# A change to a kernel

A Trainium2 kernel in raw Bass. Each change is traced through the code before it is run; then its result is given, and at the end why.

## The inputs

From the reference program:

~~~python
D_MODEL = 1024
BATCH = 1
SEQ = 256
DEPTH = 4
N_MIXERS = 3
N_RET_LAYERS = (DEPTH + 2) // 3
N_CONV_LAYERS = (DEPTH + 1) // 3
N_ATTN_LAYERS = DEPTH // 3
RET_QK_DIM = 256
RET_HEADS = D_MODEL // RET_QK_DIM
RET_V_DIM = 2 * RET_QK_DIM
RET_CHUNK = 128
RET_ROPE_BASE = 10000.0
RET_QK_WIDTH = RET_HEADS * RET_QK_DIM
RET_V_WIDTH = RET_HEADS * RET_V_DIM
RET_IN_WIDTH = 2 * RET_QK_WIDTH + 2 * RET_V_WIDTH
CONV_WIDTH = 31
CONV_PAD = (CONV_WIDTH - 1) // 2
ATTN_HEAD_DIM = 64
ATTN_HEADS = D_MODEL // ATTN_HEAD_DIM
DILATION_GROUPS = ((128, 1), (512, 4), (2048, 16))
N_ATTN_GROUPS = len(DILATION_GROUPS)
ATTN_IN_WIDTH = N_ATTN_GROUPS * 3 * ATTN_HEADS * ATTN_HEAD_DIM
ROPE_THETA = 500000.0
ROT_DIM = ATTN_HEAD_DIM // 4
FFN_HIDDEN = -(-8 * D_MODEL // (3 * 256)) * 256
RMS_EPS = 1e-6
LN_EPS = 1e-5
MASK_VALUE = -1e30
DEPTH_2 = 2
N_META = 16
EPS = 1e-6
A_HEADS = 4
A_WIDTH = D_MODEL
A_HEAD_DIM = A_WIDTH // A_HEADS
A_CHUNK = 64
B_WIDTH = D_MODEL
B_BLOCKS = 8
def setup_inputs(seed=0):
    out = dict(first_inputs(seed))
    for name, value in second_inputs(seed + 1).items():
        if name != "x":
            out[name + "_2"] = value
    return out
def setup_inputs(seed=0):
    import zlib
    import numpy as np
    out = dict(_drawn_inputs(seed))
    spreads = {}
    factors = {'mlstm_norm_2': 4.501,
     'lru_conv_b_2': 8.0,
     'lru_b_r_2': 200.0,
     'lru_b_i_2': 64.0,
     'c_lambda_2': 8.0,
     'c_subln_2': 20.739,
     'norm_mlp_2': 2.836,
     'lru_w_r_2': 3.277}
    for name, (base, spread) in spreads.items():
        noise = np.random.default_rng([zlib.crc32(name.encode()), seed]).standard_normal(out[name].shape)
        drawn = base * np.exp(spread * noise) if base else spread * noise
        out[name] = __import__('jax').numpy.asarray(drawn.astype(out[name].dtype))
    for name, factor in factors.items():
        out[name] = (out[name] * factor).astype(out[name].dtype)
    return out
~~~

## The kernel

This version passes the check below. Parts that the changes do not touch are left out, as marked.

~~~python
from contextlib import ExitStack
import math
import concourse.bass as bass
from concourse import mybir
import numpy as np
F32 = mybir.dt.float32
F32R = mybir.dt.float32r
ALU = mybir.AluOpType
ACT = mybir.ActivationFunctionType
AX = mybir.AxisListType.X
P = 128
D = 1024
DC = D // P
S1 = 256
META = 16
# ... lines 16 to 24 left out
MOST_PE_TAPS = max(PE_TAPS)
# ... lines 26 to 29 left out
AB_IN = 6 * DC
LRU_TAPS, LRU_C = 4, 8.0
C_HEADS, C_QK = 8, 64
# ... lines 33 to 42 left out
SLOTS = 4
SUB = 4
SUBS = 4
CUT_TILE = 2
SLOT_TILES = 11
# ... lines 48 to 50 left out
    def __init__(self, name, units, tiles=8, upo=1, pairs=False, body=0):
        self.name, self.units, self.tiles, self.upo, self.pairs = name, units, tiles, upo, pairs
# ... lines 53 to 74 left out
    loads, split = [0] * SLOTS, [0] * SLOTS
    for ph, after in zip(seq, seq[1:] + [None]):
        ph.out0, ph.pair0, ph.sub0, ph.after = out, pair, sub, after
        ph.chunkwise = ph.name.startswith(("ffn_in", "ret_qk", "att_in", "conv_"))
# ... lines 79 to 150 left out
def att_out_parts():
    tiles = [(o, pair) for o in (0, 1) for pair in range(4)] + [(o, pair) for o in (0, 1) for pair in range(4, 7)]
# ... lines 153 to 172 left out
def build(nc, dram, out, const_at):
    at_a, at_b, at_c = const_at
    phases = plan()
    ph = {x.name: x for x in phases}
    with ExitStack() as ctx:
# ... lines 178 to 183 left out
        raw = [sb(f"weights{s}", [P, SLOT_TILES, P]) for s in range(SLOTS)]
# ... lines 185 to 217 left out
        proj2 = chunks(arena, 0, AB_IN, S2)
# ... lines 219 to 225 left out
        part = chunks(arena, 20544, 2, S2)
# ... lines 227 to 246 left out
        rms_eps, ln_eps, one = const("rms_eps"), const("ln_eps"), const("one")
        x_loaded = sem("x_loaded")
        params_loaded = sem("params_loaded")
        consts_loaded = sem("consts_loaded")
# ... lines 251 to 253 left out
        weights_loaded = [sem(f"weights{s}_loaded") for s in range(SLOTS)]
# ... lines 255 to 263 left out
        out_evacuated = sem("out_evacuated")
# ... lines 265 to 275 left out
        dve_chain = sem("dve_chain")
# ... lines 277 to 286 left out
        def evacuated(phase, n=None):
# ... lines 288 to 362 left out
        c_pt, c_pt_tail = region(c_raw, 17 * S2, 3 * P), region(c_raw, 17 * S2 + 3 * P, 2 * META)
# ... lines 364 to 369 left out
        lam_s = chunks(arena, 64 * S2, 1, 2 * C_QK + 8)[:, 0, :]
# ... lines 371 to 384 left out
        prepared = sem("swaps_cleared_then_gate_weights_split")
        att_rounded, c_scaled, c_rounded = sem("att_rounded"), sem("c_output_scaled"), sem("c_output_rounded")
        c_sem = sems("c_", "lam_in lam_exp swapped roped v_turned v_ready scores_ready max_ready p_ready "
# ... lines 388 to 395 left out
        block = ctx.enter_context(nc.Block())
# ... lines 397 to 415 stand in the diff
                        sp.wait_ge(split_ready, i * (phase.slots * phase.sps) + (phase.sub0 + (s - phase.slots + 1) * phase.sps))
                        load(phase, s, i * phase.slots + s)
            for c in range(0, DC, 2):
                sp.wait_ge(final_ready, c + 2)
                sp.dma_start(out[:, c:c + 2, :], y[:, c:c + 2, META:S2]).then_inc(out_stored, 16)
            sp.wait_ge(out_stored, 16 * DC // 2)
        @block.gpsimd
        def _(pool):
            def diff_attention_swaps():
                phase, roped, swapped = ph["c_in"], c_sem["roped"], c_sem["swapped"]
                half = 8
                pool.wait_ge(out_evacuated, evacuated(phase, 1))
                nc.gpsimd.memset(c_t, 0.0).then_inc(prepared, 1)
                pool.wait_ge(prepared, 3)
                for i in range(1, C_HEADS + 1):
                    pool.wait_ge(out_evacuated, evacuated(phase, 2 if i == 1 else i * phase.body - 2))
                    if i > 1:
                        pool.wait_ge(roped, i - 1)
# ... lines 434 to 436 left out
            def attention_swaps():
# ... lines 438 to 440 left out
                nc.gpsimd.memset(att_t, 0.0).then_inc(prepared, 1)
                pool.wait_ge(prepared, 1)
# ... lines 443 to 454 left out
            pool.dma_start(h[:, :, 0:META], dram["meta"]).then_inc(meta_loaded, 16)
            pool.dma_start(w_gates[:, :, :], dram["ab_gates"]).then_inc(meta_loaded, 16)
            pool.wait_ge(split_ready, DC)
            pool.dma_start(cb[:, 0:sum(n for _, n in at_b.values())], dram["const_b"]).then_inc(meta_loaded, 16)
            attention_swaps()
            pool.wait_ge(x_ready, 2 * DEPTH * DC)
            pool.dma_start(cb[:, 0:sum(n for _, n in at_c.values())], dram["const_c"]).then_inc(consts2_loaded, 16)
            pool.dma_start(w_r, dram["lru_w_r"]).then_inc(consts2_loaded, 16)
            pool.dma_start(w_i, dram["lru_w_i"]).then_inc(consts2_loaded, 16)
            diff_attention_swaps()
        @block.tensor
        def _(pe):
# ... lines 467 to 512 left out
            def dense_outputs(phase, src, n, ready, begin=0, cut_unit=None):
                banks = SLOTS if phase.upo == 1 else 2
                dense(phase, src, n, out_evacuated, FREE_BANKS + phase.out0 - banks + 1, ready, begin, cut_unit)
# ... lines 516 to 525 left out
            def post_sum(k, n, phase=None):
                chunks_added = DC if phase is None else DC - 1
                pe.wait_ge(y_added, FREE_SQUARES + DC * post_index(k) + chunks_added)
                last = nc.tensor.matmul(PS[:, 4, 0:n], mean, ssum[:, 0:n], start=True, stop=phase is None)
                if phase is not None:
# ... lines 531 to 549 left out
            def ret_queries(phase, layer, src, ready):
                first_units(phase, src, ready)
# ... lines 552 to 558 stand in the diff
                pe.wait_ge(rstd_ready, 4 * layer + 1)
                multiply(phase, 1, 3, PS[:, 3, 0:S1], src)
# ... lines 561 to 586 left out
            def retention(j, layer):
# ... lines 588 to 590 left out
                def weigh(hd, half):
# ... lines 592 to 607 left out
                def part_output(sub, o, quarter, cut=False):
                    pe.wait_ge(split_ready, phase.sub0 + sub + 1)
                    for k in range(SUB):
                        pe.wait_ge(R["split"], ret_split(j, SUB * quarter + k))
# ... lines 612 to 813 left out
            def gates_and_branch(src, ready):
                phase = ph["ab_xb"]
                pe.wait_ge(prepared, 2)
                pe.wait_ge(out_evacuated, evacuated(phase, 1 - SLOTS))
                for k in range(DC):
# ... lines 819 to 822 left out
                    if k % SUB == 0:
                        pe.wait_ge(split_ready, phase.sub0 + k // SUB + 1)
# ... lines 825 to 832 left out
            def mlstm(src):
# ... lines 834 to 875 left out
                tiles = ((8, 9, 10, 11), (12, 13, 14, 15), (0, 1, 2, 3), (4, 5), (6, 7))
# ... lines 877 to 934 left out
            def diff_attention(src, ready):
                A = c_sem
# ... lines 937 to 1073 left out
                                  lambda k: (ret_sem["split"], ret_split(j, k)), 1)
# ... lines 1075 to 1077 left out
                                lambda k: (conv_sem["split"], k + 1), lambda u: PS[:, u, 0:S1], 3)
# ... lines 1079 to 1109 left out
        def _(act):
# ... lines 1111 to 1114 left out
                act.wait_ge(act_chain, chain[0])
            def split_part(phase, i, u, j):
# ... lines 1117 to 1123 stand in the diff
                if not isinstance(i, int) or i * (phase.body * phase.sps) + free > 0:
                    act.wait_ge(sub_multiplied, i * (phase.body * phase.sps) + free)
                nc.scalar.activation(w_hi[phase.ring(sub)][:, 0:n, :], raw[slot][:, j * SUB:j * SUB + n, :], ACT.Copy)\
                    .then_inc(hi_ready, 1)
            def split(phase, i, u):
                for j in range(phase.sps):
                    split_part(phase, i, u, j)
            def first_parts(phase, begin, end):
                for sub in range(begin, end):
                    split_part(phase, 0, sub // 2, sub % 2)
            def stream(phase, unit, begin=0):
                turns = phase.units // phase.body
                with act.Fori(begin, turns - 1) as i:
# ... lines 1137 to 1139 left out
                for u in range(phase.body):
                    if u + 1 < phase.body:
                        split(phase, turns - 1, u + 1)
                    elif phase.after and not phase.after.chunkwise:
                        split(phase.after, 0, 0)
                    if phase.after and phase.after.chunkwise and u >= phase.body - 2:
# ... lines 1146 to 1154 left out
            def evacuate_values(j, phase):
                groups = phase.body // 4
                def decay(hd):
                    act.wait_ge(ret_sem["exponent_ready"], 4 * j + hd + 1)
                    nc.scalar.activation(ret_decay[:, hd, :], ret_exp[:, hd, :], ACT.Exp).then_inc(ret_sem["decay_ready"], 1)
# ... lines 1160 to 1182 left out
            def evacuate_y(k, phase, bias=None, ahead=False):
                banks = SLOTS if phase.upo == 1 else 2
                per = phase.body // phase.upo
                def unit(i, u, first_bank=0):
# ... lines 1187 to 1190 left out
                    extra = {} if bias is None else {"bias": param(bias, 0, DC)[:, bass.ds(i * per + o, 1)]}
                    if ahead and isinstance(i, int) and i == 0:
# ... lines 1193 to 1197 left out
                    nc.scalar.activation(y[:, i * per + o, 0:S1], acc, ACT.Copy if bias is None else ACT.Identity, **extra)\
# ... lines 1199 to 1207 left out
            def stream_ahead(phase, unit):
# ... lines 1209 to 1212 left out
                unit(0, 2)
# ... lines 1214 to 1227 stand in the diff
                unit(1, 3)
            def stream_late(phase, unit, ahead=False):
                turns = phase.units // phase.body
                def turn(i, first, last=False):
                    for u in range(phase.body):
                        if u + 1 < phase.body or not last:
                            split(phase, i, u + 1)
                        elif phase.after:
# ... lines 1236 to 1238 left out
                        elif not first:
# ... lines 1240 to 1249 left out
            def square_h(k, phase, scaled_by=None, number=0, ahead=False):
                per = phase.body // phase.upo
                n = COLUMNS2[k >= 19]
                def unit(i, u):
# ... lines 1254 to 1268 left out
                    if k == 20:
                        nc.scalar.activation(y[:, i * per + o, META:S2], h[:, i * per + o, META:S2], ACT.Copy,
# ... lines 1271 to 1275 left out
            def rms(n, power=-0.5, eps=True, bank=4):
                step(nc.scalar.activation(lnv[:, 0:n], PS[:, bank, 0:n], ACT.Ln, **({"bias": rms_eps} if eps else {})))
                nc.scalar.activation(rstd[:, 0:n], lnv[:, 0:n], ACT.Exp, scale=power).then_inc(rstd_ready, 1)
# ... lines 1279 to 1294 left out
            def split_residual(k, phase, residues=False):
# ... lines 1296 to 1304 left out
                    nc.scalar.activation(hi, value, ACT.Copy, scale=param("norm_w", col + c)).then_inc(xh_ready, 1)
# ... lines 1306 to 1314 stand in the diff
                    return
# ... lines 1316 to 1323 left out
            def evacuate_queries(phase, layer):
# ... lines 1325 to 1333 left out
                    unit(0, u, 4)
# ... lines 1335 to 1341 stand in the diff
                split(phase, 2, 0)
                unit(1, 2)
                unit(1, 3)
                if layer == 0:
                    step(nc.scalar.activation(lg, param("decay", 0, 16), ACT.Exp))
                    nc.scalar.activation(lg, lg, ACT.Ln, bias=one, scale=-1.0).then_inc(ret_sem["lg_ready"], 1)
                stream(phase, unit, 2)
            def gated_pairs(phase, layer):
                def gate(i, q, slot):
                    act.wait_ge(gate_scaled, i * 2 + (FFN * layer + q + 1))
                    nc.scalar.activation(ffn_gate[:, slot, :], ffn_gate[:, slot, :], ACT.Silu).then_inc(gate_ready, 1)
                def rounded(i, q, slot):
                    act.wait_ge(pair_done, i * 2 + (FREE_PAIRS + phase.pair0 + q + 1))
                    nc.scalar.activation(hid_hi[:, i * 2 + q, :], ffn_part[:, slot, :], ACT.Copy).then_inc(part_hi, 1)
                def turn(i, after=None):
                    for u in range(phase.body):
                        if u + 1 < phase.body or after is None:
# ... lines 1359 to 1386 left out
            def retention(j, phase):
                R = ret_sem
                def rounded(hd, half=None):
                    act.wait_ge(R["scaled"], 5 * j + hd + (half or 0) + 1)
                    part = slice(0, 4) if half is None else slice(2 * half, 2 * half + 2)
                    nc.scalar.activation(proj1_r[:, 32 + 4 * hd:36 + 4 * hd, :][:, part, :], ret_o[:, part, :], ACT.Copy)\
                        .then_inc(R["rounded"], 1)
                for hd in range(RET_HEADS):
# ... lines 1395 to 1405 left out
                    nc.scalar.activation(rstd[:, 0:S1], lnv[:, 0:S1], ACT.Exp, scale=-0.5).then_inc(R["rstd_ready"], 1)
# ... lines 1407 to 1451 left out
            def conv(after):
# ... lines 1453 to 1459 left out
                nc.scalar.activation(rstd[:, 0:S1], lnv[:, 0:S1], ACT.Exp, scale=-0.5).then_inc(C["rstd_ready"], 1)
# ... lines 1461 to 1547 left out
            def branch_projection():
                A, phase = ab_sem, ph["ab_xb"]
                for m in range(phase.units):
# ... lines 1551 to 1558 left out
                    if m == 0:
                        act.wait_ge(A["log_in"], 1)
                        step(nc.scalar.activation(r_l, r_e, ACT.Exp))
                        nc.scalar.activation(r_l, r_l, ACT.Ln, bias=one[0:A_HEADS, :]).then_inc(A["log_ready"], 1)
                    if m == 3:
                        act.wait_ge(A["floor_in"], 1)
                        nc.scalar.activation(r_en, r_sum, ACT.Exp, scale=-1.0).then_inc(A["floor_ready"], 1)
# ... lines 1566 to 1590 left out
            def mlstm():
# ... lines 1592 to 1612 left out
                def factor(hd):
                    act.wait_ge(A["sum_ready"], hd + 1)
                    step(nc.scalar.activation(lnv[:, :], PS[:, 6, 0:S2], ACT.Ln, bias=rms_eps, scale=float(D) / A_DIM))
                    nc.scalar.activation(ab_r, lnv[:, :], ACT.Exp, scale=-0.5).then_inc(A["rstd_ready"], 1)
# ... lines 1617 to 1621 left out
                def decay(c):
                    nc.scalar.activation(lru_a[:, c, :], lru_a[:, c, :], ACT.Exp, scale=lam8[:, c:c + 1]).then_inc(L["decay_ready"], 1)
                def logarithm(n):
                    act.wait_ge(L["tanh_ready"], DC)
                    act.wait_ge(L["input_ready"], DC)
                    part = slice(n * half, (n + 1) * half)
                    nc.scalar.activation(y[:, part, :], lru_r[:, part, :], ACT.Ln, bias=one).then_inc(L["logged"], 1)
                def inverse(n):
                    act.wait_ge(L["logged"], n + 1)
                    part = slice(n * half, (n + 1) * half)
                    nc.scalar.activation(y[:, part, :], y[:, part, :], ACT.Exp, scale=-1.0).then_inc(L["inverse_ready"], 1)
# ... lines 1633 to 1687 left out
            def diff_attention():
                A = c_sem
# ... lines 1690 to 1692 left out
                def exp(i, u):
                    keys = slice(0, QUERIES[u][1])
                    act.wait_ge(A["max_ready"], i * 2 + (u - 1))
                    for e in range(2):
                        last = nc.scalar.activation(c_p[:, 2 * u + e, keys], c_s[:, 2 * u + e, keys],
                                                    ACT.Exp, bias=c_max[:, u, 2 + e:3 + e], scale=0.125,
# ... lines 1699 to 1706 left out
                def copy_p(i):
                    act.wait_ge(A["p_turned"], i * 2 - 2)
                    nc.scalar.activation(c_pt, PS[:, 6, 0:3 * P], ACT.Copy)
                    nc.scalar.activation(c_pt_tail[0:META, :], PS[0:META, 6, 3 * P:3 * P + 2 * META], ACT.Copy).then_inc(A["pt_ready"], 1)
# ... lines 1711 to 1713 left out
                def factor(i):
# ... lines 1715 to 1717 left out
                    nc.scalar.activation(c_r, c_ln, ACT.Exp, scale=-0.5).then_inc(A["rstd_ready"], 1)
                def rounded(i):
                    act.wait_ge(c_scaled, i - 2)
                    nc.scalar.activation(c_hi[:, i - 3, :], c_o, ACT.Copy).then_inc(c_rounded, 1)
                def take(i, u, dst, bank):
# ... lines 1723 to 1729 stand in the diff
                    split(phase, i, 1)
                    if norm:
                        factor(i)
                    take(i, 0, proj2[:, i + C_HEADS, :], 1)
# ... lines 1734 to 1736 left out
                    if weigh:
# ... lines 1738 to 1740 left out
                    take(i, 1, c_vs, 0)
# ... lines 1742 to 1750 stand in the diff
                turn(2, True, False)
# ... lines 1752 to 1786 left out
            nc.scalar.activation(lam_t[:, 1, :], lam_t[:, 0, :], ACT.Exp).then_inc(lru_sem["softplus_ready"], 1)
            for layer in range(DEPTH):
# ... lines 1789 to 1798 left out
                elif layer % 3 == 1:
# ... lines 1800 to 1816 left out
                if after.chunkwise:
                    first_parts(after, after.subs - 2, after.subs - 1)
                post_norm(4 * layer + 3, S1, eps=False)
                if after.chunkwise:
# ... lines 1821 to 1824 left out
            for layer in range(2):
                if layer == 0:
                    branch_projection()
                    gate_projection()
# ... lines 1829 to 1836 stand in the diff
                post_norm(17 + 2 * layer, COLUMNS2[layer], -1.0)
# ... lines 1838 to 1841 left out
        def _(dve):
# ... lines 1843 to 1848 left out
            def split_part(phase, i, u, j):
                slot = u % phase.slots
                n = min(SUB, phase.tiles - j * SUB)
                sub = u * phase.sps + j
                dve.wait_ge(hi_ready, i * (phase.body * phase.sps) + (phase.sub0 + sub + 1))
                nc.vector.tensor_tensor(w_lo[phase.ring(sub)][:, 0:n, :], raw[slot][:, j * SUB:j * SUB + n, :],
                                        w_hi[phase.ring(sub)][:, 0:n, :].bitcast(F32), ALU.subtract).then_inc(split_ready, 1)
            def split(phase, i, u):
                for j in range(phase.sps):
                    split_part(phase, i, u, j)
            def first_parts(phase, begin, end):
                for sub in range(begin, end):
                    split_part(phase, 0, sub // 2, sub % 2)
            def stream(phase, unit=None, begin=0):
                turns = phase.units // phase.body
                with dve.Fori(begin, turns - 1) as i:
# ... lines 1865 to 1868 left out
                for u in range(phase.body):
                    if u + 1 < phase.body:
                        split(phase, turns - 1, u + 1)
                    elif phase.after and not phase.after.chunkwise:
                        split(phase.after, 0, 0)
                    if phase.after and phase.after.chunkwise and u >= phase.body - 2:
# ... lines 1875 to 1879 left out
            def pre_norm(k, number, src, n, weight, col):
                dve.wait_ge(rstd_ready, k + 1)
                def rest(c):
                    dve.wait_ge(xh_ready, DC * number + c + 1)
                    nc.vector.tensor_tensor(xn_lo[n][:, c, :], xt[:, c % 4, 0:n], xn_hi[n][:, c, :].bitcast(F32), ALU.subtract)\
                        .then_inc(x_split, 1)
                for c in range(DC):
# ... lines 1887 to 1890 left out
                    if c >= 2:
                        rest(c - 2)
                rest(DC - 2)
                rest(DC - 1)
            def stream_ahead(phase, unit):
# ... lines 1896 to 1899 left out
                unit(0, 2)
# ... lines 1901 to 1914 stand in the diff
                unit(1, 3)
            def stream_late(phase, unit, ahead=False):
                turns = phase.units // phase.body
                def turn(i, first, last=False):
                    for u in range(phase.body):
                        if u + 1 < phase.body or not last:
                            split(phase, i, u + 1)
                        elif phase.after:
# ... lines 1923 to 1925 left out
                        elif not first:
# ... lines 1927 to 1936 left out
            def sum_squares(k, phase, n, unit=None, rest=None, late=False, ahead=False, meanwhile=None):
# ... lines 1938 to 1942 left out
                def output(i, u):
# ... lines 1944 to 1948 left out
                    straight = isinstance(i, int) and i == phase.units // phase.body - 1 and o == per - 1
# ... lines 1950 to 1958 left out
                    if rest:
                        rest(i, u)
                if ahead and phase.upo == 1:
                    stream_ahead(phase, output)
                elif late and phase.upo > 1:
                    stream_late(phase, output, ahead)
                elif ahead:
# ... lines 1966 to 1971 left out
            def split_residual(k, phase, residues=False):
# ... lines 1973 to 1976 left out
                def rest(c):
                    dve.wait_ge(xh_ready, DC * number + c + 1)
                    lo, value, hi = xn_lo[S1][:, c, :], x[:, c, :], xn_hi[S1][:, c, :].bitcast(F32)
                    if residues:
                        lo, value, hi = in_residues(lo), by_residue(value), in_residues(hi)
                    stt(lo, value, param("norm_w", col + DC + c), hi, ALU.mult, ALU.subtract).then_inc(x_split, 1)
# ... lines 1983 to 1985 left out
                if k < 0:
# ... lines 1987 to 2009 stand in the diff
                dve.sem_inc(y_added, 1)
# ... lines 2011 to 2019 left out
            def add_to_h(k, phase, scaled_by=None, number=0, factor=False, ahead=False):
# ... lines 2021 to 2024 left out
                def unit(i, u):
                    o = u // phase.upo
                    m = i * per + o
                    if ahead and isinstance(i, int) and i == 0:
# ... lines 2029 to 2042 left out
                def rest(i, u):
                    o = u // phase.upo
                    m = i * per + o
                    weight, col = scaled_by
                    dve.wait_ge(xh_ready, i * per + (DC * number + o + 1))
                    stt(xn_lo[S2][:, bass.ds(m, 1), :].rearrange("p c t -> p (c t)"), h[:, m, :],
                        param(weight, col, DC)[:, bass.ds(m, 1)],
                        xn_hi[S2][:, bass.ds(m, 1), :].rearrange("p c t -> p (c t)").bitcast(F32), ALU.mult, ALU.subtract)\
                        .then_inc(x_split, 1)
                sum_squares(k, phase, n, unit, rest if scaled_by else None, late=True, ahead=ahead)
            def last_attention_to_h():
# ... lines 2054 to 2060 left out
                def one(c):
                    dve.wait_ge(sub_multiplied, multiplied(phase, c + 1))
                    nc.vector.tensor_tensor(x[:, c, :], x[:, c, :], PS[:, c, 0:S1], ALU.add).then_inc(out_evacuated, 1)
                def rest(c):
                    dve.wait_ge(xh_ready, DC * number + c + 1)
                    stt(xn_lo[S1][:, c, :], x[:, c, :], param("norm_mlp", DC + c), xn_hi[S1][:, c, :].bitcast(F32),
                        ALU.mult, ALU.subtract).then_inc(x_split, 1)
# ... lines 2068 to 2075 left out
                rest(0)
                square(0)
                rest(1)
                square(1)
                split(phase, 1, 2)
                rest(2)
                square(2)
                rest(3)
# ... lines 2084 to 2099 stand in the diff
                nc.vector.tensor_copy(hi, t).then_inc(part_hi, 1)
                dve.wait_ge(part_hi, i + (first + number + 1))
# ... lines 2102 to 2120 left out
            def columns(number, bank):
                dve.wait_ge(row_turned, LATE_MIXERS.index(number) + 1)
                nc.vector.tensor_copy(token_column, PS[:, bank, 0:8].rearrange("p (t n) -> p t n", n=4)[:, :, 0]).then_inc(column_ready, 1)
            def gated_pairs(phase, layer):
                def gate(i, q, slot, acc):
                    nc.vector.tensor_tensor(ffn_gate[:, slot, :], acc, rstd[:, 0:S1], ALU.mult).then_inc(gate_scaled, 1)
                def combine(i, q, slot, acc):
                    dve.wait_ge(gate_ready, i * 2 + (phase.pair0 + q + 1))
                    nc.vector.tensor_tensor(ffn_part[:, slot, :], acc, ffn_gate[:, slot, :], ALU.mult).then_inc(pair_done, 1)
                def rest(i, q, slot):
                    m = i * 2 + q
                    dve.wait_ge(part_hi, i * 2 + (FFN * layer + q + 1))
                    nc.vector.tensor_tensor(hid_lo[:, m, :], ffn_part[:, slot, :], hid_hi[:, m, :].bitcast(F32), ALU.subtract)\
                        .then_inc(part_lo, 1)
                def turn(i, after=None):
                    for u in range(phase.body):
                        if u + 1 < phase.body or after is None:
# ... lines 2138 to 2175 left out
            def square_relu(phase, n):
                first = hidden0[phase.name]
                def unit(i, u):
                    dve.wait_ge(out_evacuated, i * phase.body + evacuated(phase, u + 1))
                    nc.vector.tensor_tensor(part[:, u % 2, 0:n], silu[:, u % 2, 0:n], silu[:, u % 2, 0:n], ALU.mult).then_inc(part_ready, 1)
                    dve.wait_ge(part_ready, i * phase.body + (first - DEPTH * FFN + u + 3))
                    m = i * phase.body + u
                    split_hidden(mlp_hi[:, m, 0:n], mlp_lo[:, m, 0:n], part[:, u % 2, 0:n], i * phase.body, u, first)
                stream_late(phase, unit)
            def queries(j, phase):
# ... lines 2186 to 2193 left out
                def begin(m, parity):
# ... lines 2195 to 2199 left out
                def end(m, parity):
# ... lines 2201 to 2209 left out
                def turn(i, last=False):
                    for u in range(phase.body):
                        split(*((values, 0, 0) if last and u == phase.body - 1 else (phase, i, u + 1)))
                        (end if u % 2 else begin)(i * 2 + (u // 2 - 3), 1 - u // 2)
                turns = phase.units // phase.body
                split(phase, 1, 0)
                add_squares(2 * layer)
# ... lines 2217 to 2223 stand in the diff
                dve.wait_ge(row_ready, LATE_MIXERS.index(2 * layer) + 1)
                begin(0, 0)
                split(phase, 2, 0)
                end(0, 0)
# ... lines 2228 to 2230 left out
                columns(2 * layer, 4)
                for u in range(values.units):
# ... lines 2233 to 2236 left out
                    if u < 6:
                        m = u // 2 + 5
                        (end if u % 2 else begin)(m, m % 2)
                    elif u in (6, 8, 10, 12):
# ... lines 2241 to 2259 left out
            def retention(j, layer):
# ... lines 2261 to 2275 left out
                def scale(hd, half=None):
                    part = slice(0, 4) if half is None else slice(2 * half, 2 * half + 2)
                    dve.wait_ge(R["gated"], 4 * j + hd + 1)
                    dve.wait_ge(R["rstd_ready"], 4 * j + hd + 1)
                    nc.vector.tensor_tensor(ret_o[:, part, :], proj1[:, 32 + 4 * hd:36 + 4 * hd, :][:, part, :],
                                            spread(rstd[:, 0:S1], part.stop - part.start), ALU.mult).then_inc(R["scaled"], 1)
                def rest(hd, n):
                    return nc.vector.tensor_tensor(proj1_r[:, 8 * n + 2 * hd:8 * n + 2 * hd + 2, :], ret_o[:, 2 * n:2 * n + 2, :],
                                                   proj1_r[:, 32 + 4 * hd + 2 * n:34 + 4 * hd + 2 * n, :].bitcast(F32), ALU.subtract)
                def rest_of_head(hd):
                    dve.wait_ge(R["rounded"], first_split + hd + 1)
                    rest(hd, 0)
                    rest(hd, 1).then_inc(R["split"], 1)
                    dve.wait_ge(R["split"], first_split + hd + 1)
                def rest_of_half(n):
                    dve.wait_ge(R["rounded"], first_split + 3 + n + 1)
                    rest(3, n).then_inc(R["split"], 1)
# ... lines 2293 to 2313 left out
            def conv_tiles(m):
                w = param("conv_w_dw", 0, DC * CONV_TAPS)[:, bass.ds(m * CONV_TAPS, MOST_PE_TAPS)]
                tiles = conv_diag[:, bass.ds(m * MOST_PE_TAPS, MOST_PE_TAPS), :]
                nc.vector.tensor_tensor(tiles, spread(block_ident, MOST_PE_TAPS),
                                        w.unsqueeze(2).to_broadcast((P, MOST_PE_TAPS, BLOCK)), ALU.mult).then_inc(conv_sem["diag_ready"], 1)
            def conv():
# ... lines 2320 to 2409 left out
                def rest(c):
                    dve.wait_ge(C["rounded"], c + 1)
                    nc.vector.tensor_tensor(conv_lo[:, c, :], conv_mix[:, c, :], conv_hi[:, c, :].bitcast(F32), ALU.subtract)\
                        .then_inc(C["split"], 1)
# ... lines 2414 to 2421 left out
            def attention():
# ... lines 2423 to 2464 left out
                def rest(i):
                    dve.wait_ge(att_rounded, i)
                    nc.vector.tensor_tensor(by_residue(att_lo[:, i - 1, :]), in_residues(PS[:, 5, 0:S1]),
                                            by_residue(att_hi[:, i - 1, :].bitcast(F32)), ALU.subtract).then_inc(A["mixed"], 1)
                def turn(i, attend, after=None):
                    for n in range(NU):
# ... lines 2471 to 2494 left out
                        if n == 8:
                            rope(i, 2)
                            if attend:
                                rest(i)
                def last_turn(i):
# ... lines 2500 to 2518 left out
                    rest(i)
# ... lines 2520 to 2526 left out
                dve.wait_ge(row_ready, LATE_MIXERS.index(4) + 1)
# ... lines 2528 to 2537 stand in the diff
                turn(DC - 1, True, phase.after)
                last_turn(DC)
            def split_gates():
# ... lines 2541 to 2543 left out
                for gate, at in enumerate((0, GATE_F)):
                    raw_gate = w_gates[:, :, gate * A_HEADS:(gate + 1) * A_HEADS]
                    hi, lo = (part[:, :, at:at + A_HEADS] for part in (gates_hi, gates_lo))
                    step(nc.vector.tensor_copy(hi, raw_gate))
                    last = nc.vector.tensor_tensor(lo, raw_gate, hi.bitcast(F32), ALU.subtract)
                last.then_inc(prepared, 1)
            def gate_rows(part):
                A = ab_sem
                bias_i, bias_f = param("if_bias", 0)[0:A_HEADS, :], param("if_bias", 1)[GATE_F:GATES, :]
                if part == 0:
# ... lines 2554 to 2557 left out
                if part == 1:
# ... lines 2559 to 2562 left out
                if part == 2:
# ... lines 2564 to 2607 left out
            def mlstm():
# ... lines 2609 to 2611 left out
                def columns():
                    dve.wait_ge(A["turned"], 1)
                    for st, (_, tl) in enumerate(TILES2):
                        last = nc.vector.tensor_copy(ab_col[0:tl, st, :], PS[0:tl, 7, st * 4:st * 4 + 4])
                    last.then_inc(A["cols_ready"], 1)
# ... lines 2617 to 2634 left out
                def gated(hd):
# ... lines 2636 to 2639 left out
                    nc.vector.tensor_tensor(ab_hh, ab_hh, proj2[:, 24 + 2 * hd:26 + 2 * hd, :], ALU.mult).then_inc(A["h_ready"], 1)
# ... lines 2641 to 2698 left out
            def softplus(part):
                L = lru_sem
                lam = param("lru_lambda", 0, DC)
                neg, e, z, z2 = (lam_t[:, n, :] for n in range(4))
                def terms(numbers):
                    for n in numbers:
                        step(nc.vector.tensor_tensor(e, e, z2, ALU.mult))
                        step(nc.vector.tensor_scalar(e, e, 1.0 / n, None, ALU.add))
                if part == 0:
                    dve.wait_ge(L["softplus_ready"], 1)
                    step(nc.vector.tensor_scalar(z, e, 2.0, None, ALU.add))
                    step(nc.vector.reciprocal(z, z))
# ... lines 2711 to 2720 stand in the diff
                    step(nc.vector.tensor_scalar(lam8, e, -LRU_C, None, ALU.mult))
                    step(nc.vector.tensor_scalar(lam8_neg, e, LRU_C, None, ALU.mult))
# ... lines 2723 to 2744 left out
            def lambdas():
                A = c_sem
                dve.wait_ge(consts2_loaded, 48)
                for n in range(2):
                    last = nc.vector.tensor_tensor_reduce(lam_s[:, 8 + C_QK * n:8 + C_QK * (n + 1)], param("c_lambda", 2 * n * C_QK, C_QK),
                                                          param("c_lambda", (2 * n + 1) * C_QK, C_QK), 1.0, 0.0, ALU.mult, ALU.add,
                                                          lam_s[:, n:n + 1])
                last.then_inc(A["lam_in"], 1)
                nc.vector.tensor_scalar(subln, param("subln"), 1.0 - LAMBDA_INIT, None, ALU.mult)
                dve.wait_ge(A["lam_exp"], 1)
                step(nc.vector.tensor_tensor(lam_s[:, 4:5], lam_s[:, 3:4], lam_s[:, 2:3], ALU.subtract))
                nc.vector.memset(proj2[:, 0:C_HEADS, 0:META], 0.0)
                step(nc.vector.tensor_scalar(neg_lam, lam_s[:, 4:5], -LAMBDA_INIT, None, ALU.add))
            def diff_attention():
                A = c_sem
                phase = ph["c_in"]
                after = phase.after
                NU = phase.body
                causal = const("causal").rearrange("p (s t) -> p s t", s=2)
                def columns():
                    dve.wait_ge(row_turned, len(LATE_MIXERS) + 1)
                    for st, (_, tl) in enumerate(TILES2):
                        last = nc.vector.tensor_copy(c_col[0:tl, st, :], PS[0:tl, 7, st * 4:st * 4 + 4])
                    last.then_inc(column_ready, 1)
# ... lines 2769 to 2802 left out
                def turn(i, weigh, norm):
# ... lines 2804 to 2810 stand in the diff
                        columns()
# ... lines 2812 to 2816 left out
                        rest_o(i)
# ... lines 2818 to 2824 stand in the diff
                turn(1, False, False)
# ... lines 2826 to 2843 left out
                dve.wait_ge(A["mixed"], C_HEADS - 2)
# ... lines 2845 to 2849 left out
                dve.wait_ge(A["mixed"], C_HEADS - 1)
# ... lines 2851 to 2854 left out
            def final_norm():
                dve.wait_ge(rstd_ready, 21)
                for c in range(0, DC, 2):
                    dve.wait_ge(xh_ready, DC * (2 * DEPTH + 4) + c + 2)
                    pair = y[:, c:c + 2, META:S2]
# ... lines 2860 to 2862 left out
            dve.sem_inc(part_ready, 2)
# ... lines 2864 to 2870 stand in the diff
                split_residual(4 * layer - 1, ph[(f"ret_qk{layer}", "conv_in", "att_in")[layer % 3]], layer == 2)
# ... lines 2872 to 2878 left out
                elif layer % 3 == 1:
# ... lines 2880 to 2888 left out
                if not ph[f"ffn_out{layer}"].after.chunkwise:
# ... lines 2890 to 2894 left out
            mlstm()
# ... lines 2896 to 2902 stand in the diff
            add_to_h(20, ph["mlp_out1"], factor=True)
            final_norm()
def kernel(**inputs):
# ... lines 2906 to 2926 left out
    def by_parts(u, parts):
        parts = [np.concatenate([u[o, :, head * P:(head + 1) * P] for o, head in part], 1) for part in parts]
        return np.concatenate([np.stack([np.concatenate(parts[2 * n:2 * n + 2], 1) for n in range(4)]), u[4:]])
    def chunkwise(u):
# ... lines 2931 to 2935 left out
    arrays["meta"] = np.ascontiguousarray(a["meta_tokens_2"].T.reshape(DC, P, META).transpose(1, 0, 2))
# ... lines 2937 to 2999 left out
    dram = {k: nc.dram_tensor("in_" + k, v.shape, F32, kind="ExternalInput").ap() for k, v in arrays.items()}
# ... lines 3001 to 3004 left out
~~~

## The check

Each version is built for the chip and then run in the instruction-level simulator with its race detector on. The run must end, and the outputs must be finite and agree with the reference within bounds. A version can fail by a data race, a semaphore race, a deadlock, NaN or inf, wrong values, a read of memory that it has not written, or a refusal by the build. The simulator fills memory that was never written with NaN and refuses most reads of bytes that still belong to an earlier tile. The race detector takes semaphore waits and drains, with what follows from them, as order. Queue order serves between TensorE's matmuls and transposes, except in the row-tile case below; on another engine it does not order a compute instruction's write after an earlier compute instruction's read, whatever the distance. It also counts as data races, when nothing orders them, two engines on one PSUM bank and 32-partition quadrant, reads included; two matmuls from different row tiles of one tiling mode into one bank and quadrant; and two Pool instructions in which different Q7 cores both read or both write the same 16 partitions, the cores being counted from each operand's start partition. A wait on an engine's compute instruction covers its earlier compute instructions. Most reads of SBUF or PSUM bytes last written under another tensor's name are refused, padding included.

## Change 1, to the kernel above

~~~diff
--- before.py
+++ after.py
@@ -397,19 +397,21 @@
         @block.sync
         def _(sp):
             sp.dma_start(par[:, :], dram["params"]).then_inc(params_loaded, 16)
+            def load(phase, slot, unit, begin=0, end=None, loaded=None):
+                end = phase.tiles if end is None else end
+                sp.dma_start(raw[slot][:, begin:end, :].rearrange("p k f -> p (k f)"),
+                             dram[phase.name][unit, :, begin * P:end * P]).then_inc(loaded or weights_loaded[slot], 16)
+            load(phases[0], 0, 0, 0, SUB, consts_loaded)
             sp.dma_start(x[:, 0:X_FIRST, :], dram["x"][:, 0:X_FIRST, :]).then_inc(x_loaded, 16)
-            def load(phase, slot, unit):
-                n = phase.tiles * P
-                sp.dma_start(raw[slot][:, 0:phase.tiles, :].rearrange("p k f -> p (k f)"),
-                             dram[phase.name][unit, :, 0:n]).then_inc(weights_loaded[slot], 16)
             for phase in phases:
                 for s in range(phase.slots):
                     if phase.split0[s]:
                         sp.wait_ge(split_ready, phase.split0[s])
-                    load(phase, s, s)
+                    load(phase, s, s, SUB if phase is phases[0] and s == 0 else 0)
                     if phase is phases[0] and s == 0:
                         sp.dma_start(x[:, X_FIRST:, :], dram["x"][:, X_FIRST:, :]).then_inc(x_rest_loaded, 16)
                 if phase is phases[0]:
+                    sp.wait_ge(consts_loaded, 16)
                     sp.dma_start(ca[:, :], dram["const_a"]).then_inc(consts_loaded, 16)
                 with sp.Fori(1, phase.units // phase.slots) as i:
                     for s in range(phase.slots):
@@ -552,7 +554,7 @@
                 pe.wait_ge(out_evacuated, FREE_BANKS + phase.out0)
                 multiply(phase, 1, 0, PS[:, 0, 0:S1], src)
                 if layer == 0:
-                    pe.wait_ge(consts_loaded, 16)
+                    pe.wait_ge(consts_loaded, 32)
                 input_mean(2 * layer)
                 multiply(phase, 1, 1, PS[:, 1, 0:S1], src)
                 multiply(phase, 1, 2, PS[:, 2, 0:S1], src)
@@ -1117,7 +1119,7 @@
                 slot = u % phase.slots
                 n = min(SUB, phase.tiles - j * SUB)
                 sub = u * phase.sps + j
-                if j == 0:
+                if j == (1 if phase is phases[0] and isinstance(i, int) and i == u == 0 else 0):
                     act.wait_ge(weights_loaded[slot], i * (16 * phase.body // phase.slots)
                                 + 16 * (phase.loads0[slot] + u // phase.slots + 1))
                 free = phase.sub0 + sub + 1 - (phase.subs - SUBS)
@@ -1214,14 +1216,14 @@
                 split(phase, 1, 2)
                 unit(0, 3)
                 split(phase, 1, 3)
+                if not phase.after.chunkwise:
+                    split(phase.after, 0, 0)
                 unit(1, 0)
                 if phase.after.chunkwise:
                     first_parts(phase.after, 0, 2)
                 unit(1, 1)
                 if phase.after.chunkwise:
                     first_parts(phase.after, 2, 4)
-                else:
-                    split(phase.after, 0, 0)
                 unit(1, 2)
                 if phase.after.chunkwise:
                     first_parts(phase.after, 4, phase.after.subs - 2)
@@ -1306,9 +1308,12 @@
                 def square(c):
                     nc.scalar.activation(squares[:, c, :], x[:, c, :], ACT.Square).then_inc(squares_ready, 1)
                 if k < 0:
+                    act.wait_ge(consts_loaded, 16)
                     for c in range(DC):
+                        if c < 2:
+                            split_part(phase, 0, 0, c)
                         chunk(c)
-                        if c % 2:
+                        if c > 2 and c % 2:
                             split(phase, 0, c // 2)
                     for c in range(DC):
                         square(c)
@@ -1335,7 +1340,7 @@
                 split(phase, 1, 2)
                 unit(1, 0)
                 if layer == 0:
-                    act.wait_ge(consts_loaded, 16)
+                    act.wait_ge(consts_loaded, 32)
                 first_factor(2 * layer)
                 split(phase, 1, 3)
                 unit(1, 1)
@@ -1723,7 +1728,8 @@
                     act.wait_ge(sub_multiplied, i * (NU * phase.sps) + multiplied(phase, u + 1))
                     nc.scalar.activation(dst, PS[:, bank, 0:dst.shape[-1]], ACT.Copy).then_inc(out_evacuated, 1)
                 def turn(i, weigh, norm):
-                    split(phase, i, 0)
+                    if weigh:
+                        split(phase, i, 0)
                     if norm:
                         square(i)
                     take(i, -1, proj2[:, i, META:S2], 0)
@@ -1742,9 +1748,12 @@
                     exp(i, 1)
                 LAST = C_HEADS
                 split(phase, 0, 1)
+                act.wait_ge(A["lam_in"], 1)
+                nc.scalar.activation(lam_s[:, 2:4], lam_s[:, 0:2], ACT.Exp).then_inc(A["lam_exp"], 1)
+                split(phase, 0, 2)
                 take(0, 0, proj2[:, 0, META:S2], 0)
-                split(phase, 0, 2)
                 take(0, 1, proj2[:, C_HEADS, :], 1)
+                split(phase, 1, 0)
                 post_norm(18, S2)
                 turn(1, False, False)
                 act.wait_ge(column_ready, len(LATE_MIXERS) + 1)
@@ -1829,8 +1838,6 @@
                     mlstm()
                     square_h(17, ph["ab_out"], ("norm_mlp", 0), ahead=True)
                 else:
-                    act.wait_ge(c_sem["lam_in"], 1)
-                    nc.scalar.activation(lam_s[:, 2:4], lam_s[:, 0:2], ACT.Exp).then_inc(c_sem["lam_exp"], 1)
                     diff_attention()
                     square_h(19, ph["c_out"], ("norm_mlp", DC), ahead=True)
                 relu(ph[f"mlp_in{layer}"], COLUMNS2[layer])
@@ -1901,14 +1908,14 @@
                 split(phase, 1, 2)
                 unit(0, 3)
                 split(phase, 1, 3)
+                if not phase.after.chunkwise:
+                    split(phase.after, 0, 0)
                 unit(1, 0)
                 if phase.after.chunkwise:
                     first_parts(phase.after, 0, 2)
                 unit(1, 1)
                 if phase.after.chunkwise:
                     first_parts(phase.after, 2, 4)
-                else:
-                    split(phase.after, 0, 0)
                 unit(1, 2)
                 if phase.after.chunkwise:
                     first_parts(phase.after, 4, phase.after.subs - 2)
@@ -1987,23 +1994,27 @@
                     for c in range(DC):
                         if c == X_FIRST:
                             dve.wait_ge(x_rest_loaded, 16)
+                        if c < 2:
+                            split_part(phase, 0, 0, c)
                         rest(c)
-                        if c % 2:
+                        if c > 2 and c % 2:
                             split(phase, 0, c // 2)
                     return
+                if k < 10:
+                    softplus(k // 2)
                 dve.wait_ge(rstd_ready, k + 1)
                 dve.sem_inc(y_added, 1)
                 for c in range(DC):
                     scale(c)
+                    if c == 1:
+                        rest(0)
                     add(c)
-                    if c:
+                    if c > 1:
                         rest(c - 1)
                     for sub in range(phase.subs - 2, DC):
                         if c == (sub if sub >= phase.subs else sub - 1):
                             split_part(phase, 0, sub // 2, sub % 2)
                 rest(DC - 1)
-                if k in (1, 3):
-                    softplus(k // 2 + 1)
             def post_norm(k, col):
                 first = DC * post_index(k)
                 dve.wait_ge(rstd_ready, k + 1)
@@ -2084,16 +2095,16 @@
                 square(3)
                 split(phase, 1, 3)
                 one(4)
+                split(phase.after, 0, 0)
                 one(5)
                 rest(4)
+                one(6)
+                rest(5)
+                one(7)
+                rest(6)
+                rest(7)
                 square(4)
-                rest(5)
-                one(6)
-                split(phase.after, 0, 0)
-                rest(6)
-                one(7)
                 square(5)
-                rest(7)
                 square(6)
                 square(7)
             def split_hidden(hi, lo, t, i, number, first):
@@ -2217,7 +2228,7 @@
                 split(phase, 1, 1)
                 split(phase, 1, 2)
                 if j == 0:
-                    dve.wait_ge(consts_loaded, 16)
+                    dve.wait_ge(consts_loaded, 32)
                 rotation_tables(2 * layer, const("ret_cos"), const("ret_sin"))
                 token_row_ready()
                 split(phase, 1, 3)
@@ -2528,10 +2539,10 @@
                 split(phase, 0, 7)
                 rope(0, 0)
                 split(phase, 0, 8)
+                split(phase, 0, 9)
                 rope(0, 1)
-                split(phase, 0, 9)
+                columns(4, 7)
                 rope(0, 2)
-                columns(4, 7)
                 dve.wait_ge(column_ready, LATE_MIXERS.index(4) + 1)
                 with dve.Fori(1, DC - 1) as i:
                     turn(i, True)
@@ -2711,10 +2722,10 @@
                     step(nc.vector.tensor_tensor(z, z, e, ALU.mult))
                     step(nc.vector.tensor_tensor(z2, z, z, ALU.mult))
                     step(nc.vector.memset(e, 1.0 / 21))
-                    terms(range(19, 5, -2))
-                elif part == 1:
-                    terms((5, 3, 1))
+                elif part < 4:
+                    terms(((19, 17, 15), (13, 11, 9), (7, 5, 3))[part - 1])
                 else:
+                    terms((1,))
                     step(nc.vector.tensor_tensor(e, e, z, ALU.mult))
                     step(nc.vector.tensor_scalar(neg, lam, -1.0, 0.0, ALU.mult, ALU.max))
                     step(stt(e, e, 2.0, neg, ALU.mult, ALU.add))
@@ -2804,7 +2815,7 @@
                     if weigh:
                         weights(i, 0)
                         weights(i, 1)
-                    split(phase, i, 0)
+                        split(phase, i, 0)
                     rope(i)
                     split(phase, i, 1)
                     if not weigh:
@@ -2818,7 +2829,9 @@
                     split(phase, i, 2)
                 LAST = C_HEADS
                 split(phase, 0, 1)
+                lambdas()
                 split(phase, 0, 2)
+                split(phase, 1, 0)
                 dve.wait_ge(rstd_ready, 18 + 1)
                 nc.vector.tensor_tensor(c_cos, rope_cos, rstd[:, :], ALU.mult)
                 step(nc.vector.tensor_tensor(c_sin, rope_sin, rstd[:, :], ALU.mult))
@@ -2864,7 +2877,6 @@
             dve.wait_ge(params_loaded, 16)
             lam = param("lru_lambda", 0, DC)
             stt(lam_t[:, 0, :], lam, -1.0, lam, ALU.mult, ALU.min).then_inc(lru_sem["lam_ready"], 1)
-            softplus(0)
             dve.wait_ge(x_loaded, 16)
             for layer in range(DEPTH):
                 j = layer // 3
@@ -2896,7 +2908,6 @@
             add_to_h(17, ph["ab_out"], ("norm_mlp", 0), 2 * DEPTH + 1, ahead=True)
             square_relu(ph["mlp_in0"], S2)
             add_to_h(18, ph["mlp_out0"], ("norm_mix", DC), 2 * DEPTH + 2, True)
-            lambdas()
             diff_attention()
             last_attention_to_h()
             square_relu(ph["mlp_in1"], S1)
~~~

### Trace

1. Hunks in order.
 - sync: `load` gains `begin`, `end`, `loaded`. Tiles 0 to 3 of the first unit signal `consts_loaded`, the rest signal `weights_loaded[0]`. `const_a` now waits for 16 and brings the count to 32.
 - PE, ACT (`first_factor`) and DVE (`rotation_tables`): `consts_loaded` 16 becomes 32.
 - ACT `split_part`: the `weights_loaded` wait moves to j == 1 for the first unit.
 - ACT and DVE `stream_ahead`: `split(phase.after, 0, 0)` moves before `unit(1, 0)`.
 - `split_residual` on both engines: first unit split by parts. On DVE, `rest(0)` comes before `add(1)` and softplus is spread over five calls.
 - ACT and DVE diff attention: `split(phase, 1, 0)` is hoisted, the lambda exponential moves inside, and `lambdas()` runs after `split(phase, 0, 1)`.
 - `last_attention_to_h`: split, rest and square are reordered.
 - DVE attention: `split(0, 9)` and `columns(4, 7)` come earlier.
 - softplus: the terms are redistributed.

2. Do two DMAs on `consts_loaded` mix their increments? The first raises it 0 to 16. SP then executes `sp.wait_ge(consts_loaded, 16)` before issuing `const_a`, so 17 to 32 belong to the second alone. The Trainium skill's DMA page says only the full 16 means that all data landed. ACT's wait for 16 therefore covers tiles 0 to 3, and the waits for 32 cover `const_a`. Closed for the printed waits.

3. Is every byte of unit 0 covered? Tiles 0..3 use columns 0 to 512, and the second load uses `begin=SUB` up to `phase.tiles`. In `split_part`, j = 0 follows `act.wait_ge(consts_loaded, 16)`, and j = 1 waits for `weights_loaded[0]` at 16. The later count 16 * (loads0 + u // slots + 1) is unchanged, since the slot still gets one increment of 16 per unit. DVE reads `raw` only after `hi_ready`. Closed.

4. Split order at k < 0. ACT: part 0, chunk 0, part 1, chunk 1, chunk 2, chunk 3, unit 1, then units 2 and 3 at c = 5 and 7. DVE: part 0, rest 0, part 1, rest 1, then the same. No unit is repeated or lost (`c > 2 and c % 2` gives 3, 5, 7), and the engines agree. Closed.

5. Softplus. The printed calls with 4 * layer - 1 give k = 3, 7 and hence parts 1 and 3. Parts 0, 2 and 4 need k = 1, 5, 9, whose call lines are left out, though k = 1 was already served by the old `k in (1, 3)`. Terms run 19, 17, 15 / 13, 11, 9 / 7, 5, 3 / 1 after the 1/21 seed, the old series. `softplus_ready` comes from an ACT instruction issued before the layers, so no cycle shows. The storage of `lam_t` is left out.

6. `rest(0)` before `add(1)`: it waits on `xh_ready` for chunk 0, which needs `add(0)`, already issued. At c = 2 `rest(1)` follows, at c = 7 `rest(6)`, then `rest(7)`. Each runs once and in order. ACT's `chunk` body is left out, but nothing printed makes chunk 0 need chunk 1.

7. `stream_ahead`: can the hoisted split deadlock? With two subs per unit and four ring places, the after-phase's first unit needs unit 6 = (1, 2) multiplied. `unit(0, 2)` stands earlier, as does `split(phase, 1, 2)`. `unit(1, 0)` is not needed. Both engines make the same move. In `last_attention_to_h`, `one(4)` precedes the split and only `one(2)` is needed for unit 6. The squares 4 to 7 come last; whether ACT needs one sooner is in left-out lines. No cycle shows.

8. Attention 0: ACT's matching order and `rope` are left out, so the moves of `split(0, 9)` and `columns(4, 7)` cannot be decided here.

9. Diff attention, split counts. ACT now issues units (0,1), (0,2), (1,0) and then `turn(1, False, False)`, which skips its first split. DVE does likewise, and `turn(2, True, False)` splits unit (2,0) itself. The counts match. For unit (0,2), ring reuse needs neither unit (0,0) nor (0,1) multiplied; for (1,0), only unit (0,0). Neither PE unit needs a later evacuation on the printed lines. Closed.

10. `lambdas()` cycle? DVE issues `lam_in`, then waits `lam_exp`. ACT, after `split(0, 1)`, waits `lam_in` and issues the exponential. DVE's `split(0, 1)` needs only an earlier ACT instruction. No deadlock.

11. `lambdas()` also contains `nc.vector.memset(proj2[:, 0:C_HEADS, 0:META], 0.0)`. Who uses those columns first? ACT's `take(0, 0, proj2[:, 0, META:S2], 0)` leaves columns 0 to 15 alone, so the memset is their only printed writer here. Pool's first head passes `pool.wait_ge(out_evacuated, evacuated(phase, 2 if i == 1 else ...))` and `prepared` at 3, then swaps the rotary halves into `c_t`. For i = 1 there is no `roped` wait.

12. Old order: the memset preceded DVE's `split(0, 1)`. That split's `split_ready` led to PE unit 1, then ACT `take(0, 1)`, then `out_evacuated`, then Pool. The memset was ordered before the swap by the waits.

13. New order: DVE does `split(0, 1)`, then `lambdas()`, then `split(0, 2)`. `take(0, 1)` waits for `multiplied(phase, 2)`, units 0 and 1 only, whose splits precede the memset. Does ACT's `lam_in` wait restore the order? No: `last.then_inc(A["lam_in"], 1)` fires before the memset, which stands after `dve.wait_ge(A["lam_exp"], 1)`. ACT's `split(0, 2)` waits only on weights and `sub_multiplied`; DVE's half of it is not awaited by `take`. `prepared` reaches 3 from Pool's own memset. No printed wait puts the memset before Pool's swap of head 0. For i = 2, `roped` at 1 restores order.

14. Does the swap read columns 0 to 15? Its copy lines are left out. Queries fill only META:S2 while keys at `i + C_HEADS` fill all of S2, and the zeroing of the query's first 16 columns serves a full-width reader. A query and key pair swapped at width S2 would be one. DVE's own rope follows the memset on its queue, after a step on the chain. The exposure is Pool's.

15. A related exposure: `lam_s` lies in `arena` at 64 * S2, and Pool's `memset(c_t)` waits only for the first evacuation. That is after ACT's exponential, but not after DVE's reads of `lam_s[:, 2:5]`. The place of `c_t` is left out, so this stays open.

16. Weighing. Steps 2 to 7 and 9 to 10 close on printed lines; steps 8 and 15 cannot be decided. Step 13 is a lost order that holds on every schedule, and it becomes a data race if the head 0 swap spans the meta columns, which the purpose of the zeroing suggests. The forecast is a DVE write against a Pool read of `proj2[:, 0, 0:META]`, with the unseen copy width as the main doubt.

Verdict before the run: it fails with a data race (chance of passing: 40 in 100).

### Result

The version failed with a data race.

~~~text
RaceCondition: Single-core race (core 0)
READ(arena_49) without proper synchronization with prior op WRITE(arena_49) which is DVE instruction #2808, but this READ is only synchronized with DVE instructions through #2805. The current op is SDMA packets on SWDGE queue 0 (qPoolDynamic) engines 0,1,2,3,4,5,6,7 (#102 on engine 0).
Prior Instruction I-23013 : DVE Memset wait:S[dve_chain]>=95 out=[dt.float32@arena_49_set:[[25376, 128], [272, 8], [1, 16]]] mode=Const constant=0 
Current Instruction I-1760 :  PL DMACopy wait:S[out_evacuated]>=318 out=[dt.float32@arena_49_set+7344:[[25376, 8], [272, 2], [1, 272]]] in=[dt.float32@arena_49_set+203008:[[25376, 8], [2176, 2], [1, 272]]] queue=qPoolDynamic mode=Copy oob_is_err=True cce_op=AluOpType.bypass single_packet=False ant_dge_precooked=False  update:S[c_swapped]+=16
~~~

## Trying a fix

Step 13 found it: DVE #2808 is the memset of `proj2[:, 0:C_HEADS, 0:META]`, and the SWDGE read waits for `out_evacuated` 318 yet covers only through #2805, by count the `lam_in` reduce. The memset must precede that increment, which ACT awaits before both evacuations.

~~~diff
--- before.py
+++ after.py
@@ -2757,4 +2757,6 @@
                 A = c_sem
                 dve.wait_ge(consts2_loaded, 48)
+                step(nc.vector.tensor_scalar(subln, param("subln"), 1.0 - LAMBDA_INIT, None, ALU.mult))
+                nc.vector.memset(proj2[:, 0:C_HEADS, 0:META], 0.0)
                 for n in range(2):
                     last = nc.vector.tensor_tensor_reduce(lam_s[:, 8 + C_QK * n:8 + C_QK * (n + 1)], param("c_lambda", 2 * n * C_QK, C_QK),
@@ -2762,8 +2764,6 @@
                                                           lam_s[:, n:n + 1])
                 last.then_inc(A["lam_in"], 1)
-                nc.vector.tensor_scalar(subln, param("subln"), 1.0 - LAMBDA_INIT, None, ALU.mult)
                 dve.wait_ge(A["lam_exp"], 1)
                 step(nc.vector.tensor_tensor(lam_s[:, 4:5], lam_s[:, 3:4], lam_s[:, 2:3], ALU.subtract))
-                nc.vector.memset(proj2[:, 0:C_HEADS, 0:META], 0.0)
                 step(nc.vector.tensor_scalar(neg_lam, lam_s[:, 4:5], -LAMBDA_INIT, None, ALU.add))
             def diff_attention():
~~~

The memset now stands before the reduce that raises `lam_in`; ACT awaits that before `take(0, 0)` and `take(0, 1)`, so Pool's `out_evacuated` wait covers it. The `step` on `subln` keeps a `dve_chain` wait in front of the memset, and `split(0, 1)` has awaited ACT's earlier work. No fixed semaphore count changes, provided `step` counts itself, which is likely. A second race later in the diff attention or in `last_attention_to_h` could still show. Chance of passing: 82 in 100.

The patched version passed the check.

The run confirms that the `out_evacuated` wait now covers the memset (the patched version was not run on a chip). The patch cures the fault: the write itself comes earlier. It gives up the overlap of the `subln` scaling with ACT's exponential, since `lam_in` now stands behind that `step` and the memset; the memset itself used to wait for `lam_exp`. The try's "must precede that increment" is too strict: a wait by Pool on an increment carried by the memset itself or by a later DVE compute instruction would also order the read. That `step` was not tested apart. The memset alone, before DVE's `split(phase, 0, 1)`, may be another place; it was not run, and the earlier users of those bytes are in left-out lines.

## Why change 1 failed

The check's rule decides: waits, with what follows from them, make order, and a wait on an engine's compute instruction covers that instruction and its earlier compute instructions, not its later ones. Before the change `lambdas()` stood ahead of DVE's `split(phase, 0, 1)`, the chain of step 12. The Trainium skill's DMA page says the issuing sequencer, not the DMA engine, waits on semaphores, so no semaphore wait held this read for the memset on a chip either.

The trace in hindsight. The forecast was right. Step 13 decided it. Step 14's full-width reader was a guess from the purpose of the zeroing, as the copy was left out; the message confirms it with `[1, 272]`.

Step 7's "only `one(2)` is needed for unit 6" rested on left-out PE lines. `PS[:, c, 0:S1]` shows a bank for each chunk, so bank reuse from chunk 2 is not supported there.

Steps 5 and 6 also leaned on left-out lines, as did step 9 where it says that neither PE unit needs a later evacuation; step 8 was left undecided for such lines. Step 16's claim that steps 2 to 7 and 9 to 10 close on printed lines was therefore false for steps 5, 6, 7 and 9, which themselves name left-out lines or rest on them. The patched version keeps those moves, so their doubts are settled for the check. Step 15's doubt about `lam_s` under `c_t` goes the same way: the patched version has the same `memset(c_t, 0.0)` and the same wait before it.

To carry over. When a block is moved later past an instruction whose semaphore chain released a consumer on another engine or a DMA, list every write in the block, incidental memsets included, and every read of bytes that the consumer writes, and find a wait that still covers each; an increment inside the block covers at most its own instruction and what stands before it.
